# A change to a kernel

A Trainium2 kernel in raw Bass. Each change is traced through the code before it is run; then its result is given, and at the end why.

## The inputs

From the reference program:

~~~python
D_MODEL = 1024
BATCH = 1
SEQ = 2048
DEPTH = 1
GRID_W = 64
CTX_LEN = 256
DN_HEADS = 4
DN_HEAD_DIM = 128
DN_WIDTH = DN_HEADS * DN_HEAD_DIM
DN_CHUNK = 64
DN_CONV_W = 3
HY_WIDTH = 256
HY_BANDS = 16
HY_EMB = 1 + 2 * HY_BANDS
HY_ORDER = 64
HY_CONV_W = 3
HY_TARGET = 1e-2
HY_FAST = 0.3
HY_SLOW = 1.5
SC_WIDTH = 256
SC_CONV_W = 3
N_BRANCH = 3
A_COLS = 4 * DN_WIDTH + 4 * DN_HEADS
B_OFF = A_COLS
C_OFF = B_OFF + 3 * HY_WIDTH
G_OFF = C_OFF + 3 * SC_WIDTH
N_IN = G_OFF + N_BRANCH * D_MODEL
N_EXPERTS = 16
CAPACITY_FACTOR = 2
EXPERT_FF = 768
NORM_EPS = 1e-6
kernel_name = "hybrid_deltanet_hyena_shortconv_ecmoe_diffusion"
~~~

The reference program's inputs, by name, type and shape:

~~~text
x: float32 [1, 2048, 1024]
c: float32 [1, 1024]
ctx: float32 [1, 256, 1024]
c_ctx: float32 [1024]
ada_w: float32 [1, 1024, 6144]
ada_b: float32 [1, 6144]
norm1_g: float32 [1, 1024]
norm2_g: float32 [1, 1024]
w_in: float32 [1, 1024, 6672]
dn_conv_w: float32 [1, 3, 1536]
dn_a_log: float32 [1, 2, 4]
dn_dt_bias: float32 [1, 2, 4]
dn_norm_g: float32 [1, 128]
hy_conv_w: float32 [1, 3, 768]
hy_conv_b: float32 [1, 768]
hy_w1: float32 [1, 33, 64]
hy_b1: float32 [1, 64]
hy_w2: float32 [1, 64, 64]
hy_b2: float32 [1, 64]
hy_w3: float32 [1, 64, 512]
hy_freq: float32 [1, 64]
hy_d_bias: float32 [1, 256]
sc_conv_w: float32 [1, 3, 256]
w_branch_a: float32 [1, 512, 1024]
w_branch_b: float32 [1, 256, 1024]
w_branch_c: float32 [1, 256, 1024]
w_out: float32 [1, 1024, 1024]
router_w: float32 [1, 1024, 16]
exp_w_gate: float32 [1, 16, 1024, 768]
exp_w_up: float32 [1, 16, 1024, 768]
exp_w_down: float32 [1, 16, 768, 1024]
final_norm_g: float32 [1024]
~~~

## The kernel

This version passes the check below. Parts that the changes do not touch are left out, as marked.

~~~python
import math
from contextlib import ExitStack
import numpy as np
import concourse.bass as bass
from concourse import mybir
F32 = mybir.dt.float32
U32 = mybir.dt.uint32
ALU = mybir.AluOpType
ACT = mybir.ActivationFunctionType
AXX = mybir.AxisListType.X
ds = bass.ds
P = 128
D = 1024
KD = D // P
# ... lines 15 to 19 left out
HEADS, HD = 4, 128
# ... lines 21 to 26 left out
NCH = 20
# ... lines 28 to 34 left out
NE, CAP, FF = 16, 256, 768
# ... lines 36 to 44 left out
def shape_tables():
# ... lines 46 to 48 left out
    tri = np.stack([ui, li, su, sl], 1).astype(np.float32)
# ... lines 50 to 93 left out
    earlier = lambda half: ((p[:, None, None] % NE == e) & (p[:, None, None] // NE + 8 * half < t)).reshape(P, 17 * NE)
# ... lines 95 to 101 left out
def build(nc, A, out, stop=99):
# ... lines 103 to 115 left out
    with ExitStack() as top:
# ... lines 117 to 124 left out
        def sbt(stack, name, shape, dt=F32):
            return stack.enter_context(nc.sbuf_tensor(name, shape, dt))
# ... lines 127 to 140 left out
        gst = top.enter_context(ExitStack())
# ... lines 142 to 148 left out
        with ExitStack() as st:
# ... lines 150 to 173 left out
            with nc.Block() as block:
# ... lines 175 to 216 left out
                def _(act):
# ... lines 218 to 256 left out
                    def to_hT(g):
                        tiles, off, s = groups[g]
# ... lines 259 to 290 left out
                def _(dve):
# ... lines 292 to 354 left out
                    def to_hT(g):
                        tiles, off, s = groups[g]
# ... lines 357 to 435 left out
        g_all = sbt(gst, "g_all", [P, NCH, 8])
        beta = sbt(gst, "beta", [P, NCH, 8])
        egc = sbt(gst, "egc", [P, NCH, 8])
# ... lines 439 to 444 stand in the diff
        NQ = len(quads)
        with_ctx = lambda Q: quads[Q][0] == 0 and quads[Q][2] < 3
        units, first = [], []
        for Q, (tp, hp, kind) in enumerate(quads):
            first.append(len(units))
# ... lines 450 to 452 left out
        NG = len(units)
        first.append(NG)
        quad_of = [Q for Q in range(NQ) for g in range(first[Q], first[Q + 1])]
        ctx_no = {Q: i for i, Q in enumerate(Q for Q in range(NQ) if with_ctx(Q))}
        width = lambda n: CTX if n == 0 else TW
        normed_units = [g for g, u in enumerate(units) if u[1] in (0, 1)]
        turned_units = [g for g, u in enumerate(units) if u[1] in (1, 2)]
        conv_units = [g for g, u in enumerate(units) if u[1] < 3]
# ... lines 461 to 469 stand in the diff
            cb, cx = sbt(st, "cb_d", [P, 3, TW]), sbt(st, "cx", [P, 2, CTX])
            tmp = sbt(st, "tmp", [P, TB, TW])
            sg = sbt(st, "sg", [P, TB, TW])
            yb = sbt(st, "yb", [P, YB, TW])
            s2 = sbt(st, "s2", [P, SB, TW])
            nat = sbt(st, "nat", [P, NTB, TW])
            wg = sbt(st, "wg", [P, KD, 16])
            gl, gT_all = sbt(st, "gl", [P, NCH, 16]), sbt(st, "gT", [NCH * 4, 2, TW])
# ... lines 478 to 483 stand in the diff
            GD_DONE, CHAIN_AT, SUMS_AT = 22, 1, 2
            raw_in = [raw_in0] + [sem(f"raw_in{k}_d") for k in range(1, RW)]
            p1_mm, p5_mm, u2_mm, y_mm, u3_mm, z_mm, c21_mm, cx_mm = [sem(n + "_d") for n in ("p1_mm", "p5_mm", "u2_mm", "y_mm", "u3_mm", "z_mm", "c21_mm", "cx_mm")]
            s1_ok, s2_ok, s3_ok, s4_ok, t1_ok, t2_ok, t3_ok, t4_ok = [sem(n + "_d") for n in ("s1_ok", "s2_ok", "s3_ok", "s4_ok", "t1_ok", "t2_ok", "t3_ok", "t4_ok")]
            p1s_ok, p5s_ok, u2s_ok, c11_ok, c22_ok, c12_ok, cx_ok = [sem(n + "_d") for n in ("p1s_ok", "p5s_ok", "u2s_ok", "c11_ok", "c22_ok", "c12_ok", "cx_ok")]
            conv1, conv2, conv3 = sem("conv1"), sem("conv2"), sem("conv3")
            clamp_ok, sig1, sig2, sig3 = sem("clamp_ok"), sem("sig1"), sem("sig2"), sem("sig3")
            y_ok, sq_ok, sum_mm, rn1, rn2 = sem("y_ok"), sem("sq_ok"), sem("sum_mm"), sem("rn1"), sem("rn2")
            yn_ok, tr_mm, nat_ok = sem("yn_ok"), sem("tr_mm"), sem("nat_ok")
            yb_st, nat_st = [sem(f"yb_st{b}") for b in range(YB)], [sem(f"nat_st{b}") for b in range(NTB)]
            X, Y, Z = lambda Q: PS[Q % 2], PS[2], PS[3]
            def weights(Q):
                return raw_d0 if Q % RW == 0 else raw[:, Q % RW - 1]
# ... lines 497 to 500 left out
            def source(g):
                Q, i = quad_of[g], g - first[quad_of[g]]
# ... lines 503 to 505 left out
            def released(eng, g):
                if units[g][1] < 3:
                    eng.wait_ge(conv3, conv_no[g] + 1)
                else:
                    eng.wait_ge(conv1, g + 1)
# ... lines 511 to 515 left out
            def yb_stored(g):
                return 16 * sum(len(places(v)) for v in range(g % YB, g + 1, YB) if units[v][1] != 2)
            def nat_stored(r):
                return 16 * sum(len(places(turned_units[v])) for v in range(r % NTB, r + 1, NTB))
            def in_turn(Q):
# ... lines 521 to 527 stand in the diff
                        tp, hp, kind = quads[Q]
                        c0 = kind * DNW + hp * 2 * P
                        sp.dma_start(weights(Q)[:, :, :], A["w_in"][0, :, c0:c0 + 2 * P].rearrange("(k p) c -> p k c", p=P)).then_inc(raw_in[Q % RW], 16)
                    def store(g):
                        h, kind, n = units[g]
                        w = width(n)
                        chunks = w // P
                        if kind in (0, 1):
                            sp.wait_ge(yn_ok, norm_no[g] + 1)
                        if kind == 3:
                            sp.wait_ge(y_ok, g + 1)
                        if kind != 2:
                            dst = (qT_d, kT_d, None, sz_d)[kind]
                            for c in places(g):
                                sp.dma_start(dst[c:c + chunks, :, h, :].rearrange("c p t -> p c t"),
                                             yb[:, g % YB, 0:w].rearrange("p (c t) -> p c t", t=P)).then_inc(yb_st[g % YB], 16)
                        if kind in (1, 2):
                            r = turn_no[g]
                            dst = (None, kN_d, vN_d)[kind]
                            sp.wait_ge(nat_ok, r + 1)
                            for c in places(g):
                                sp.dma_start(dst[c:c + chunks, :, h, :].rearrange("c p t -> p c t"),
                                             nat[:, r % NTB, 0:w].rearrange("p (c t) -> p c t", t=P)).then_inc(nat_st[r % NTB], 16)
# ... lines 551 to 553 left out
                    sp.dma_start(tri[:, :, :], A["t_tri"]).then_inc(gw_in, 16)
                    for r in range(4):
                        sp.dma_start(ti_d[r].rearrange("(p c) -> p c", p=P), A["t_zero"]).then_inc(img_ok, 16)
                    for Q in range(1, RW):
                        load(Q)
                    done = 0
                    for Q in range(NQ):
                        while done < first[Q] - 4:
                            store(done)
                            done += 1
# ... lines 564 to 566 left out
                        if Q + RW < NQ:
                            sp.wait_ge(c21_mm, Q + 1)
# ... lines 569 to 581 stand in the diff
                        for k in range(4):
                            mm = pe.matmul(bank[:, :], lhs[:, k, :], rhs[:, k, :], start=first and k == 0, stop=k == 3, skip_group_check=not first)
                        return mm
                    def gate_rows(n):
                        off, w = gate_groups[n]
# ... lines 587 to 590 left out
                        for k in range(KD):
                            last = pe.matmul(PS[6 + n % 2][0:16, 0:w], wg[:, k, :], h_of(k, off, w), start=(k == 0), stop=(k == KD - 1))
                        last.then_inc(rows_mm, 1)
                    def gate_turn(n):
                        off, w = gate_groups[n]
                        pe.wait_ge(rows_cp, n + 1)
                        for j in range(w // P):
                            c = off // P + j
                            last = pe.transpose(PS[5][:, c * 16:(c + 1) * 16], gT[0:16, n % 2, j * P:(j + 1) * P], eye[0:16, 0:16])
                        last.then_inc(gates_tr, 1)
                    def gate_sums():
                        pe.wait_ge(gd, GD_DONE)
                        pe.wait_ge(gw_in, 48)
                        pe.wait_ge(c11_ok, SUMS_AT)
                        if SUMS_AT - 1 in ctx_no:
                            pe.wait_ge(cx_ok, ctx_no[SUMS_AT - 1] + 1)
# ... lines 607 to 611 left out
                    def gate_rows_of_sums():
                        pe.wait_ge(c11_ok, SUMS_AT + 1)
                        if SUMS_AT in ctx_no:
                            pe.wait_ge(cx_ok, ctx_no[SUMS_AT] + 1)
# ... lines 616 to 619 left out
                    def context(Q):
                        pe.wait_ge(c11_ok, Q + 1)
# ... lines 622 to 624 left out
                        last.then_inc(cx_mm, 1)
                    def norm_sum(g):
# ... lines 627 to 630 left out
                        if q >= 2:
                            pe.wait_ge(rn1, q - 1)
                        pe.matmul(PS[4 + q % 2][:, 0:w], ones[:, :], s2[:, q % SB, 0:w], start=True, stop=True).then_inc(sum_mm, 1)
                    def turn(g):
# ... lines 635 to 639 left out
                        if r >= 2:
                            pe.wait_ge(nat_ok, r - 1)
# ... lines 642 to 644 left out
                    def behind(slots):
                        for s in slots:
                            if s - 3 in norm_no:
                                norm_sum(s - 3)
                            if s - 5 in turn_no:
                                turn(s - 5)
                    for Q in range(NQ):
                        p = quads[Q][0]
                        late = in_turn(Q)
                        pe.wait_ge(raw_in[Q % RW], 16 * (Q // RW + 1))
# ... lines 655 to 662 left out
                        if Q >= 1:
                            pe.wait_ge(c12_ok, Q)
# ... lines 665 to 680 left out
                        if Q >= 1:
                            pe.wait_ge(c11_ok, Q)
                        if Q - 1 in ctx_no:
                            pe.wait_ge(cx_ok, ctx_no[Q - 1] + 1)
# ... lines 685 to 700 left out
                        behind([first[Q]])
# ... lines 702 to 708 left out
                        product(X(Q), w(Q, 1, 1), T4, False).then_inc(c21_mm, 1)
                        if Q == 0:
                            gate_turn(4)
# ... lines 712 to 718 stand in the diff
                    def kept(dst, bank, mm, used, ok, Q):
                        act.wait_ge(mm, Q + 1)
# ... lines 721 to 732 left out
                    def gate_exps():
                        act.wait_ge(sums_mm, 1)
                        for i, dst in enumerate((egc, egc, erest, erest, etot, etot)):
# ... lines 736 to 744 left out
                    def context(Q):
                        act.wait_ge(cx_mm, ctx_no[Q] + 1)
# ... lines 747 to 750 left out
                    def centre(g):
# ... lines 752 to 754 left out
                        if i < 4:
                            act.wait_ge((c11_ok, c22_ok, c12_ok, c21_mm)[i], Q + 1)
                        else:
                            act.wait_ge(cx_ok, ctx_no[Q] + 1)
                        if g >= TB:
                            act.wait_ge(y_ok, g - TB + 1)
                        if kind < 3:
                            col = R_DNW + 12 + kind * 4 + h
                            act.activation(tmp[:, g % TB, 0:w], source(g)[:, 0:w], ACT.Copy, scale=cols[:, col:col + 1]).then_inc(conv1, 1)
                        else:
                            act.activation(tmp[:, g % TB, 0:w], source(g)[:, 0:w], ACT.Copy).then_inc(conv1, 1)
# ... lines 766 to 774 left out
                    def square(g):
# ... lines 776 to 779 left out
                        act.activation(s2[:, q % SB, 0:w], yb[:, g % YB, 0:w], ACT.Square).then_inc(sq_ok, 1)
                    def root(g):
                        q, w = norm_no[g], width(units[g][2])
                        act.wait_ge(sum_mm, q + 1)
                        act.activation(s2[:, q % SB, 0:w], PS[4 + q % 2][:, 0:w], ACT.Ln, bias=epst[:, 0:1]).then_inc(rn1, 1)
                        act.wait_ge(rn1, q + 1)
                        act.activation(s2[:, q % SB, 0:w], s2[:, q % SB, 0:w], ACT.Exp, scale=-0.5).then_inc(rn2, 1)
                    def to_nat(g):
                        r, w = turn_no[g], width(units[g][2])
                        act.wait_ge(tr_mm, r + 1)
                        if r >= NTB:
                            act.wait_ge(nat_st[r % NTB], nat_stored(r - NTB))
                        act.activation(nat[:, r % NTB, 0:w], PS[6 + r % 2][:, 0:w], ACT.Copy).then_inc(nat_ok, 1)
                    def behind(slots):
                        for s in slots:
                            if s < NG:
                                centre(s)
                            if s - 6 in turn_no:
                                to_nat(s - 6)
                            if 1 <= s <= NG:
                                logistic(s - 1)
                            if s - 4 in norm_no:
                                root(s - 4)
                            if s - 1 in norm_no:
                                square(s - 1)
                    def gate_rows(n):
                        off, w = gate_groups[n]
# ... lines 807 to 810 left out
                    for Q in range(NQ):
# ... lines 812 to 817 left out
                        behind(late[0])
# ... lines 819 to 825 left out
                        behind(late[1])
                        kept(u2s, X(Q), u2_mm, c12_ok, u2s_ok, Q)
# ... lines 828 to 830 left out
                        behind(late[2])
                        behind(late[3])
                        behind([first[Q]])
                        if Q == 0:
                            gate_rows(4)
# ... lines 836 to 842 stand in the diff
                        w = width(units[g][2])
                        if units[g][1] < 3:
                            pool.wait_ge(conv3, conv_no[g] + 1)
                        else:
                            pool.wait_ge(conv1, g + 1)
# ... lines 848 to 851 left out
                def _(dve):
                    def sum1(Q):
                        dve.wait_ge(raw_in[Q % RW], 16 * (Q // RW + 1))
# ... lines 855 to 884 left out
                    def token4(p):
                        dve.wait_ge(t2_ok, p + 1)
                        if p:
                            dve.wait_ge(c21_mm, NQ // 2)
# ... lines 889 to 895 left out
                    def conv(g):
# ... lines 897 to 903 left out
                        dve.wait_ge(conv1, g + 1)
# ... lines 905 to 907 left out
                        dve.scalar_tensor_tensor(t[:, :, 0:row - 1], p[:, :, 1:row], tap(2), t[:, :, 0:row - 1],
                                                 ALU.mult, ALU.add).then_inc(conv3, 1)
                    def silu(g):
# ... lines 911 to 913 left out
                        if v >= 0 and units[v][1] != 2:
                            dve.wait_ge(yb_st[v % YB], yb_stored(v))
                        if v in turn_no:
                            dve.wait_ge(tr_mm, turn_no[v] + 1)
                        dve.tensor_tensor(yb[:, g % YB, 0:w], tmp[:, g % TB, 0:w], sg[:, g % TB, 0:w], ALU.mult).then_inc(y_ok, 1)
# ... lines 919 to 924 left out
                    def behind(slots):
                        for s in slots:
                            if s in conv_no:
                                conv(s)
                            if 1 <= s <= NG:
                                silu(s - 1)
                            if s - 4 in norm_no:
                                normed(s - 4)
# ... lines 933 to 971 left out
                    for Q in range(NQ):
# ... lines 973 to 980 left out
                        behind(late[0])
# ... lines 982 to 985 left out
                        behind(late[1])
# ... lines 987 to 990 left out
                        behind(late[2])
                        summed(Q, 0, Y, y_mm, p1s, p1s_ok, c11_ok)
                        behind(late[3])
# ... lines 994 to 996 left out
                        behind([first[Q]])
                        summed(Q, 2, Z, z_mm, u2s, u2s_ok, c12_ok)
# ... lines 999 to 1007 stand in the diff
        gm = far(mst, "gm", [P, 10, P])
        hst = top.enter_context(ExitStack())
        raw_h = far(hst, "raw_h", [P, 2, KD, 2 * P])
        raw_h_in, g_in = sem("raw_h_in"), sem("g_in")
        with ExitStack() as st:
            NL = len(LEVELS)
# ... lines 1014 to 1027 stand in the diff
            nb = [shared[:, r * 256:(r + 1) * 256] for r in range(2)]
            raw_u = [shared[64:128, 512 + r * 256:512 + (r + 1) * 256] for r in range(2)]
            prod, unit = sbt(st, "prod", [P, 64]), shared[:, 1024:1280]
# ... lines 1031 to 1033 left out
            at_ok, n_ok, nc_ok, inv, neg_ok = sem("at_ok"), sem("n_ok"), sem("nc_ok"), sem("inv"), sem("neg_ok")
# ... lines 1035 to 1037 left out
            TR_mm, v_ok, upd_mm, out_mm, sx_ok, s_ok, o_ok = sem("TR_mm"), sem("v_ok"), sem("upd_mm"), sem("out_mm"), sem("sx_ok"), sem("s_ok"), sem("o_ok")
            heads = range(HEADS)
            b4 = lambda bank: PS[bank][:, :].rearrange("p (h c) -> p h c", c=P)
            mask4 = lambda m: m.unsqueeze(1).to_broadcast([P, HEADS, P])
            def mixed(v, b, h, n, first):
                at = v[:, first, h, :]
                step = (1 - 2 * first) * HEADS * P + b
                return bass.AP(at.tensor, at.offset, [list(at.ap[0]), [2 * b, n * P // (2 * b)], [step, 2], [1, b]])
            nth = lambda s, d: 2 * s + d + 1
            level = lambda m, l: NL * m + l + 1
            chunk = lambda s, d: s if d == 0 else NCH - 1 - s
# ... lines 1049 to 1055 stand in the diff
            ROWS = 16
            INV = 3 + 2 * (ROWS - 2) + 1
# ... lines 1058 to 1082 left out
                if half == 1:
                    link(eng.tensor_copy(grid(Tb[64:128, b % 2, 1, :]), turned_grid(t[64:128, :])))
# ... lines 1085 to 1092 stand in the diff
                    padded = lambda v: v.rearrange("(q r) -> q r", r=BLK)[:, 0:ROWS * P].rearrange("q (i c) -> q i c", c=P)
                    def load_front(f):
                        if f >= 2:
# ... lines 1096 to 1101 stand in the diff
                        return cr_d[2 * d + half, c * 8 + d * 4:c * 8 + d * 4 + 4]
                    def load_sums(f):
                        for d in range(2):
                            if f >= AHEAD:
                                sp.wait_ge(Em_ok, nth(0 if f == AHEAD else f - 1, d))
                            sp.dma_start(cum_rows(f, d), sums_of(f, d).rearrange("h t -> (h t)").unsqueeze(0).to_broadcast([P, HEADS * P])).then_inc(cum_sem(f), 16)
                    def load_keys(s):
                        for d in range(2):
                            if s >= 2:
                                sp.wait_ge(q_mm, nth(s - 2, d))
                            sp.dma_start(kT[:, s % 2, d], chunked(kT_d, s, d)).then_inc(ldk[s % 2], 16)
                            sp.dma_start(qT[:, s % 2, d], chunked(qT_d, s, d)).then_inc(ldk[s % 2], 16)
                    def load_values(s):
                        for d in range(2):
                            if s >= 2:
                                sp.wait_ge(upd_mm, nth(s - 2, d))
                            sp.dma_start(kN[:, s % 2, d], chunked(kN_d, s, d)).then_inc(ldv[s % 2], 16)
                            sp.dma_start(vN[:, s % 2, d], chunked(vN_d, s, d)).then_inc(ldv[s % 2], 16)
                    def store_gram(f):
                        sp.wait_ge(nc_ok, f + 1)
                        sp.dma_start(nc_d[f].rearrange("(h r) -> h r", r=8 * BLK)[:, 0:P * P].rearrange("h (s c) -> s h c", c=P), Nc[:, f % AHEAD]).then_inc(nc_st[f % 2], 16)
# ... lines 1123 to 1139 left out
                    def load_inverse(m):
# ... lines 1141 to 1143 left out
                        sp.dma_start(T[:, m % 2].rearrange("p d h t -> p (d h) t"),
                                     ti_d[m % 4].rearrange("(e r) -> e r", r=8 * BLK)[:, 0:P * P].rearrange("e (c t) -> c e t", t=P)).then_inc(t_in[m % 2], 16)
                    def store_output(s):
# ... lines 1147 to 1156 stand in the diff
                    load_sums(2)
                    load_sums(3)
                    store_gram(0)
# ... lines 1160 to 1166 stand in the diff
                    store_blocks(0)
                    load_inverse(0)
# ... lines 1169 to 1171 left out
                    load_sums(4)
                    load_front(4)
                    for s in range(STEPS):
# ... lines 1175 to 1181 left out
                        if s + AHEAD + 1 < STEPS:
                            load_sums(s + AHEAD + 1)
                            load_front(s + AHEAD + 1)
# ... lines 1185 to 1191 left out
                        if s == STEPS - AHEAD:
                            for q in range(2):
                                c0 = B_OFF + q * HW
                                sp.wait_ge(kq_mm, nth(STEPS - 1, 1))
# ... lines 1196 to 1203 left out
                def _(pe):
                    def mm4(bank, lhsT, rhs):
                        for h in heads:
                            last = pe.matmul(b4(bank)[:, h, :], lhsT[:, h, :], rhs[:, h, :], start=True, stop=True)
# ... lines 1208 to 1225 stand in the diff
                            pe.wait_ge(at_ok, nth(f, 0))
                        mm4(front_bank(f, 3 + d), kF[:, f % 2, d], qF[:, f % 2, d]).then_inc(kq_mm, 1)
                    def merge_inner(m, l):
                        v, b = T[:, m % 2], LEVELS[l]
# ... lines 1230 to 1236 left out
                        for h in heads:
                            last = pe.matmul(b4(0)[:, h, :], Nc[:, m % AHEAD, h, :], mixed(v, b, h, 1, 0), start=True, stop=True)
                        last.then_inc(P_mm, 1)
                        pe.wait_ge(Tq_ok, level(m, l))
                        for h in heads:
                            last = pe.transpose(b4(1)[:, h, :], Tq[:, h, :], eye[:, :])
                        last.then_inc(T_tr, 1)
                    def merge_outer(m, l):
                        pe.wait_ge(P_ok, level(m, l))
                        pe.wait_ge(TT_ok, level(m, l))
                        mm4(2, TTm, E1).then_inc(U_mm, 1)
# ... lines 1248 to 1253 left out
                    def key_state(s, d):
                        if s >= 1:
                            pe.wait_ge(o_ok, nth(s - 1, d))
                        pe.wait_ge(s_ok, nth(s, d))
                        pe.wait_ge(ldk[s % 2], 64 * (s // 2 + 1))
                        mm4(4 + 2 * d, kT[:, s % 2, d], S[:, d]).then_inc(k_mm, 1)
                    def query_state(s, d):
                        mm4(5 + 2 * d, qT[:, s % 2, d], S[:, d]).then_inc(q_mm, 1)
                    def corrected(s, d):
                        pe.wait_ge(r_ok, nth(s, d))
                        pe.wait_ge(fin_ok, 2 * s + 2)
                        mm4(4 + 2 * d, TTF[:, d], R[:, d]).then_inc(TR_mm, 1)
                    def state_update(s, d):
                        pe.wait_ge(v_ok, nth(s, d))
                        pe.wait_ge(kd_ok, nth(s, d))
                        pe.wait_ge(o1_ok, nth(s, d))
                        mm4(5 + 2 * d, kN[:, s % 2, d], V[:, d]).then_inc(upd_mm, 1)
                    def output(s, d):
                        mm4(4 + 2 * d, attn(s, d), V[:, d]).then_inc(out_mm, 1)
                    for f in range(2):
                        for d in range(2):
                            key_product(f, d)
# ... lines 1276 to 1281 stand in the diff
                        for d in range(2):
                            query_product(f, d)
                    pe.wait_ge(nc_ok, AHEAD - 1)
                    merge_inner(0, 0)
                    merge_outer(0, 0)
                    pe.wait_ge(at_ok, nth(AHEAD - 1, 1))
# ... lines 1288 to 1295 left out
                    for s in range(STEPS):
                        f, m = s + AHEAD, s + 1
# ... lines 1298 to 1328 left out
                            query_product(f, 1)
                        if merging:
# ... lines 1331 to 1337 stand in the diff
                            act.wait_ge(out_mm, nth(f - DEEP, d))
                        for h in heads:
                            last = act.activation(attn(f, d)[:, h, :], cum_rows(f, d)[:, h, :], ACT.Exp, bias=column(ncum, f, d, h))
                        last.then_inc(Em_ok, 1)
                    def weighted(s, d):
                        act.wait_ge(TR_mm, nth(s, d))
                        for h in heads:
                            last = act.activation(V[:, d, h, :], b4(4 + 2 * d)[:, h, :], ACT.Copy, scale=column(beta, s, d, h))
                        last.then_inc(v_ok, 1)
                    def other_halves(m, l):
# ... lines 1348 to 1352 left out
                        act.activation(Tq[:, :, :].rearrange("p h (n t b) -> p (h n) t b", t=2, b=b), mixed(T[:, m % 2], b, 0, HEADS, 1), ACT.Copy).then_inc(Tq_ok, 1)
                    def turned(m, l):
                        act.wait_ge(T_tr, level(m, l))
                        act.activation(TTm[:, :, :].rearrange("p h c -> p (h c)"), PS[1][:, :], ACT.Copy).then_inc(TT_ok, 1)
                    def finished(m):
                        act.wait_ge(F_tr, m + 1)
                        for d in range(2):
                            act.activation(TTF[:, d].rearrange("p h c -> p (h c)"), PS[d][:, :], ACT.Copy).then_inc(fin_ok, 1)
                    def scaled(s, d):
                        act.wait_ge(q_mm, nth(s, d))
                        if s >= 2:
                            act.wait_ge(o_st[s % 2], 32 * (s // 2))
# ... lines 1365 to 1371 stand in the diff
                        other_halves(0, l)
                        turned(0, l)
                    for s in range(STEPS):
                        f, m = s + AHEAD, s + 1
                        if f < STEPS:
                            for d in range(2):
                                decay(f, d)
# ... lines 1379 to 1391 left out
                def _(pool):
                    def masked(f, d):
                        pool.wait_ge(cum_sem(f), cum_loads(f))
                        if f == 2 and d == 0:
                            pool.wait_ge(neg_ok, 1)
                        pool.tensor_tensor(cum_rows(f, d), cum_rows(f, d), mask4(off[:, d, :]), ALU.add).then_inc(cm_ok, 1)
                    def decayed_keys(s):
                        for d in range(2):
                            pool.wait_ge(ldv[s % 2], 64 * (s // 2 + 1))
                            pool.tensor_tensor(kN[:, s % 2, d], kN[:, s % 2, d], per_token(erest, s, d), ALU.mult).then_inc(kd_ok, 1)
                    def decayed_state(s, d):
                        pool.wait_ge(q_mm, nth(s, d))
                        pool.tensor_tensor(S[:, d], S[:, d], per_token(etot, s, d), ALU.mult).then_inc(sx_ok, 1)
# ... lines 1405 to 1410 left out
                    for d in range(2):
                        masked(AHEAD, d)
                    solve(pool, 1, 0)
                    for s in range(STEPS):
                        f = s + AHEAD
# ... lines 1416 to 1423 left out
                            decayed_keys(s + 1)
                        if s % 2 and f < STEPS:
# ... lines 1426 to 1435 stand in the diff
                        dve.tensor_tensor(cum_rows(f, d), cum_rows(f, d), mask4(off[:, d, :]), ALU.add).then_inc(cm_ok, 1)
                    def gram(f, d):
                        dve.wait_ge(kk_mm, nth(f, d))
                        dve.wait_ge(Em_ok, nth(f, d))
                        if d and f >= 1:
                            dve.wait_ge(nc_ok, f)
                        dst = N2[:, :, :] if d else Nc[:, f % AHEAD]
                        for h in heads:
                            last = dve.scalar_tensor_tensor(dst[:, h, :], attn(f, d)[:, h, :], column(beta, f, d, h), b4(front_bank(f, 1 + d))[:, h, :], ALU.mult, ALU.mult)
                        last.then_inc(n_ok, 1)
                    def gram_sum(f):
                        dve.wait_ge(n_ok, nth(f, 1))
                        dve.tensor_tensor(Nc[:, f % AHEAD], Nc[:, f % AHEAD], N2[:, :, :], ALU.add).then_inc(nc_ok, 1)
                    def attention(f, d):
                        dve.wait_ge(kq_mm, nth(f, d))
                        dve.tensor_tensor(attn(f, d), attn(f, d), b4(front_bank(f, 3 + d)), ALU.mult).then_inc(at_ok, 1)
                    def rest(s, d):
                        dve.wait_ge(k_mm, nth(s, d))
                        dve.wait_ge(ldv[s % 2], 64 * (s // 2 + 1))
                        if s == 0 and d == 0:
                            dve.wait_ge(neg_ok, 2)
# ... lines 1457 to 1459 left out
                    def state_added(s, d):
                        dve.wait_ge(upd_mm, nth(s, d))
                        dve.wait_ge(sx_ok, nth(s, d))
                        dve.tensor_tensor(S[:, d], S[:, d], b4(5 + 2 * d), ALU.add).then_inc(s_ok, 1)
                    def output_added(s, d):
                        dve.wait_ge(out_mm, nth(s, d))
                        dve.wait_ge(o1_ok, nth(s, d))
                        dve.tensor_tensor(O[:, s % 2, d], O[:, s % 2, d], b4(4 + 2 * d), ALU.add).then_inc(o_ok, 1)
                    def crossed(m, l):
                        dve.wait_ge(P_mm, level(m, l))
                        dve.tensor_tensor(E1[:, :, :], b4(0), mask4(lv[:, l, :]), ALU.mult).then_inc(P_ok, 1)
                    def joined(m, l):
                        b = LEVELS[l]
                        dve.wait_ge(U_mm, level(m, l))
                        t = mixed(T[:, m % 2], b, 0, HEADS, 0)
                        dve.tensor_tensor(t, t, PS[2][:, :].rearrange("p (n t b) -> p n t b", t=2, b=b), ALU.subtract).then_inc(up_ok, 1)
                    def front(f):
                        for d in range(2):
                            gram(f, d)
# ... lines 1479 to 1484 stand in the diff
                    for f in range(2):
                        for d in range(2):
                            gram(f, d)
                        gram_sum(f)
# ... lines 1489 to 1494 stand in the diff
                    front(AHEAD - 1)
                    for l in range(NL):
                        crossed(0, l)
                        joined(0, l)
                    for s in range(STEPS):
                        f, m = s + AHEAD, s + 1
# ... lines 1501 to 1524 left out
                            crossed(m, 2)
                        if ahead:
# ... lines 1527 to 1532 stand in the diff
        recycle()
        yst = top.enter_context(ExitStack())
        x0T = sbt(yst, "x0T", [P, 2, SEQ])
        ycT = sbt(yst, "ycT", [P, 2, SEQ])
        zT = sbt(yst, "zT", [P, 2, SEQ])
        with ExitStack() as st:
            raw = raw_h
# ... lines 1540 to 1543 left out
            def load_filter(eng, buf, b, done):
                rows = h_d.rearrange("(q m) c -> q m c", m=PAIRS)
                eng.dma_start(buf[0:64], rows[:, NB * b:NB * (b + 1), 0:HW]).then_inc(done, 16)
                for j in range(NB):
                    eng.dma_start(buf[64:P, j, :], rows[:, -(NB * b + j) % PAIRS, HW:2 * HW]).then_inc(done, 16)
# ... lines 1549 to 1554 left out
            p1_mm, p5_mm, c11_mm, u2_mm, c12_mm, u3_mm, c21_mm = [sem(n + "_h") for n in ("p1_mm", "p5_mm", "c11_mm", "u2_mm", "c12_mm", "u3_mm", "c21_mm")]
            s1_ok, s2_ok, s3_ok, s4_ok, t1_ok, t2_ok, t3_ok, t4_ok = [sem(n + "_h") for n in ("s1_ok", "s2_ok", "s3_ok", "s4_ok", "t1_ok", "t2_ok", "t3_ok", "t4_ok")]
            p1s_ok, p5s_ok, u2s_ok, c11_ok, c12_ok, c22_ok, x_free = [sem(n + "_h") for n in ("p1s_ok", "p5s_ok", "u2s_ok", "c11_ok", "c12_ok", "c22_ok", "x_free")]
            prod_ok, mid_ok, tap_ok, post_ok, z_tr, znat_ok = [sem(n + "_h") for n in ("prod_ok", "mid_ok", "tap_ok", "post_ok", "z_tr", "znat_ok")]
            quads = [(p, kind) for p in range(2) for kind in range(6)]
            NQ, QP = 12, 6
# ... lines 1561 to 1595 left out
            with nc.Block() as block:
                @block.sync
                def _(sp):
                    def load_raw(q):
                        c0 = B_OFF + quads[q][1] * HW
                        sp.dma_start(raw[:, q % 2], A["w_in"][0, :, c0:c0 + HW].rearrange("(k p) c -> p k c", p=P)).then_inc(raw_in[q % 2], 16)
# ... lines 1602 to 1612 left out
                    for q in range(1, NQ + 1):
                        p, kind = quads[q - 1]
                        if q + 1 < NQ:
                            sp.wait_ge(c21_mm, q)
                            load_raw(q + 1)
                        if q + 1 == NQ:
                            sp.wait_ge(c21_mm, q)
# ... lines 1620 to 1631 left out
                def _(pe):
# ... lines 1633 to 1650 left out
                    for q in range(NQ):
# ... lines 1652 to 1659 left out
                        if q >= 1:
                            pe.wait_ge(c12_ok, q)
# ... lines 1662 to 1669 left out
                        if q >= 1:
                            pe.wait_ge(c11_ok, q)
# ... lines 1672 to 1689 left out
                        product(X(q), w(q, 1, 1), T4, False).then_inc(c21_mm, 1)
                @block.scalar
                def _(act):
# ... lines 1693 to 1701 left out
                    def middle(q, i):
# ... lines 1703 to 1712 left out
                        act.wait_ge((c11_ok, c12_ok, c22_ok, c21_mm)[i], q + 1)
# ... lines 1714 to 1755 left out
                def _(dve):
# ... lines 1757 to 1772 left out
                    def product_of(q, i):
                        if quads[q][1] != 5:
                            return
                        if i == 3:
                            dve.wait_ge(c21_mm, q + 1)
# ... lines 1778 to 1976 left out
        TILES = SEQ // P
# ... lines 1978 to 1982 left out
        with ExitStack() as st:
# ... lines 1984 to 1995 left out
            with nc.Block() as block:
# ... lines 1997 to 2054 left out
                def _(act):
                    act.preload_act_table_set("natural_log_exp_and_others")
                    def store(m):
                        v = m % 2
                        act.wait_ge(c_mm, m + 1)
                        if m >= 2:
                            act.wait_ge(c_st[v], 16 * (m // 2))
                        act.activation(bk[:, v, :], PS[6 + v][:, :], ACT.Copy).then_inc(c_cp, 1)
                        act.wait_ge(c_cp, m + 1)
                        act.dma_start(fb_d[2 * m:2 * m + 2].rearrange("k r n c -> (r n) k c"), bk[:, v, :].rearrange("p (k c) -> p k c", k=2)).then_inc(c_st[v], 16)
# ... lines 2065 to 2229 left out
        with ExitStack() as st:
            raw = raw_w
# ... lines 2232 to 2238 left out
            p1_mm, p5_mm, c11_mm, u2_mm, c12_mm, u3_mm, c21_mm, o_mm = [sem(n) for n in ("p1_mm", "p5_mm", "c11_mm", "u2_mm", "c12_mm", "u3_mm", "c21_mm", "o_mm")]
            s1_ok, s2_ok, s3_ok, s4_ok = [sem(n) for n in ("s1_ok", "s2_ok", "s3_ok", "s4_ok")]
            t1_ok, t2_ok, t3_ok, t4_ok = [sem(n) for n in ("t1_ok", "t2_ok", "t3_ok", "t4_ok")]
            p1s_ok, p5s_ok, u2s_ok, c11_ok, c12_ok, c22_ok = [sem(n) for n in ("p1s_ok", "p5s_ok", "u2s_ok", "c11_ok", "c12_ok", "c22_ok")]
            sg_ok, pr_ok, add_ok = [[sem(f"{n}{i}") for i in range(4)] for n in ("sg_ok", "pr_ok", "add_ok")]
            quads = [(p, cp, j) for p in range(2) for cp in range(KD // 2) for j in range(3)]
            NQ = len(quads)
# ... lines 2246 to 2253 left out
            O = lambda q, i: PS[6 + i % 2]
# ... lines 2255 to 2507 left out
        with ExitStack() as st:
# ... lines 2509 to 2520 left out
            p1_mm, p5_mm, c11_mm, u2_mm, c12_mm, u3_mm, c21_mm = [sem(n + "_o") for n in ("p1_mm", "p5_mm", "c11_mm", "u2_mm", "c12_mm", "u3_mm", "c21_mm")]
            s1_ok, s2_ok, s3_ok, s4_ok = [sem(n + "_o") for n in ("s1_ok", "s2_ok", "s3_ok", "s4_ok")]
            t4_ok = sem("t4_ok_o")
            p1s_ok, p5s_ok, u2s_ok, c11_ok, c12_ok, c22_ok, c21_ok, xa_ok = [sem(n + "_o") for n in ("p1s_ok", "p5s_ok", "u2s_ok", "c11_ok", "c12_ok", "c22_ok", "c21_ok", "xa_ok")]
# ... lines 2525 to 2781 left out
        with ExitStack() as st:
# ... lines 2783 to 2793 left out
            raw = sbt(st, "raw_e", [P, 4, KD * FF])
# ... lines 2795 to 2804 left out
            p1_mm, p5_mm, u2_mm, y_mm, u3_mm, z_mm, c21_mm = [sem(n + "_e") for n in ("p1_mm", "p5_mm", "u2_mm", "y_mm", "u3_mm", "z_mm", "c21_mm")]
            s1_ok, s2_ok, s3_ok, s4_ok, first_ok = [sem(n + "_e") for n in ("s1_ok", "s2_ok", "s3_ok", "s4_ok", "first_ok")]
            p1s_ok, p5s_ok, u2s_ok, c11_ok, c22_ok, c12_ok, x_free = [sem(n + "_e") for n in ("p1s_ok", "p5s_ok", "u2s_ok", "c11_ok", "c22_ok", "c12_ok", "x_free")]
# ... lines 2808 to 2814 left out
            n_in, n_sq, n_ln, n_rt, n_ok, n_st, d_mm = [sem(f"tok_in{t}") for t in range(TILES)], sem("n_sq"), sem("n_ln"), sem("n_rt"), sem("n_ok_x"), sem("n_st"), sem("d_mm_x")
# ... lines 2816 to 3455 left out
~~~

## The check

Each version is built for the chip and then run in the instruction-level simulator with its race detector on. The run must end, and the outputs must be finite and agree with the reference within bounds. A version can fail by a data race, a semaphore race, a deadlock, NaN or inf, wrong values, a read of memory that it has not written, or a refusal by the build. The simulator fills memory that was never written with NaN and refuses most reads of bytes that still belong to an earlier tile.

## Change 1, to the kernel above

~~~diff
--- before.py
+++ after.py
@@ -439,6 +439,7 @@
         erest = sbt(gst, "erest", [P, NCH, 8])
         etot = sbt(gst, "etot", [P, NCH, 8])
         ncum = sbt(gst, "ncum", [P, NCH, 8])
+        off = sbt(gst, "off", [P, 2, P])
         tri = sbt(gst, "tri", [P, 4, P])
         UI, LI, SU, SL = range(4)
         quads = [(tp, hp, kind) for tp in range(2) for hp in range(2) for kind in range(4)]
@@ -461,9 +462,11 @@
         norm_no = {g: q for q, g in enumerate(normed_units)}
         turn_no = {g: r for r, g in enumerate(turned_units)}
         conv_no = {g: c for c, g in enumerate(conv_units)}
+        joint = ExitStack()
+        block = joint.enter_context(nc.Block())
+        late_units = {}
         with ExitStack() as st:
             TB, YB, SB, NTB, RW = 3, 7, 4, 3, 3
-            raw = sbt(st, "raw_d", [P, RW - 1, KD, 2 * P])
             S1, S2, S3, S4 = [sbt(st, n, [P, 4, P]) for n in ("S1_d", "S2_d", "S3_d", "S4_d")]
             T1, T2, T3, T4 = [sbt(st, n, [P, 4, TW]) for n in ("T1_d", "T2_d", "T3_d", "T4_d")]
             p1s, p5s, u2s = [sbt(st, n, [P, TW]) for n in ("p1s_d", "p5s_d", "u2s_d")]
@@ -478,6 +481,7 @@
             gT = gT_all[0:16]
             dtb, alog = sbt(st, "dtb", [P, 8]), sbt(st, "alog", [P, 8])
             gx, ge, gt = [sbt(st, n, [P, NCH, 8]) for n in ("gx", "ge", "gt")]
+            raw = sbt(st, "raw_d", [P, RW - 1, KD, 2 * P])
             crs = gT_all[:, 0, :].rearrange("r (i t) -> r i t", i=4)
             wg_in, gw_in, rows_mm, rows_cp, gates_tr = sem("wg_in"), sem("gw_in"), sem("rows_mm"), sem("rows_cp"), sem("gates_tr")
             gd, ga, sums_mm, sums_ok = sem("gd"), sem("ga"), sem("sums_mm"), sem("sums_ok")
@@ -521,7 +525,7 @@
                 late = list(range(first[Q - 1] + 2, first[Q])) if Q else []
                 return (late[0:1], late[1:2], late[2:3], late[3:4]) if len(late) == 4 else (late[0:1], [], late[1:2], [])
             gate_groups = [(0, CTX)] + [(CTX + g * TW, TW) for g in range(NT)]
-            with nc.Block() as block:
+            with ExitStack():
                 @block.sync
                 def _(sp):
                     def load(Q):
@@ -569,13 +573,12 @@
                             if with_ctx(Q):
                                 sp.wait_ge(cx_mm, ctx_no[Q] + 1)
                             load(Q + RW)
-                    while done < NG:
-                        store(done)
-                        done += 1
-                    for b in range(YB):
-                        sp.wait_ge(yb_st[b], yb_stored(max(v for v in range(b, NG, YB))))
-                    for b in range(NTB):
-                        sp.wait_ge(nat_st[b], nat_stored(max(v for v in range(b, len(turned_units), NTB))))
+                    def stored():
+                        for b in range(YB):
+                            sp.wait_ge(yb_st[b], yb_stored(max(v for v in range(b, NG, YB))))
+                        for b in range(NTB):
+                            sp.wait_ge(nat_st[b], nat_stored(max(v for v in range(b, len(turned_units), NTB))))
+                    late_units["store"], late_units["first"], late_units["stored"] = store, done, stored
                 @block.tensor
                 def _(pe):
                     def product(bank, lhs, rhs, first):
@@ -712,7 +715,7 @@
                         behind([first[Q] + 1])
                         if with_ctx(Q):
                             context(Q)
-                    behind(range(first[NQ - 1] + 2, NG + 5))
+                    late_units["pe"] = lambda: behind(range(first[NQ - 1] + 2, NG + 5))
                 @block.scalar
                 def _(act):
                     act.preload_act_table_set("natural_log_exp_and_others")
@@ -836,7 +839,7 @@
                         behind([first[Q] + 1])
                         if with_ctx(Q):
                             context(Q)
-                    behind(range(first[NQ - 1] + 2, NG + 6))
+                    late_units["act"] = lambda: behind(range(first[NQ - 1] + 2, NG + 6))
                 @block.gpsimd
                 def _(pool):
                     for g in range(NG):
@@ -999,9 +1002,7 @@
                         if Q + 1 < NQ:
                             sum4(Q + 1)
                         behind([first[Q] + 1])
-                    behind(range(first[NQ - 1] + 2, NG + 4))
-        if stop == 4:
-            return
+                    late_units["dve"] = lambda: behind(range(first[NQ - 1] + 2, NG + 4))
         dst.close()
         far = lambda stack, name, shape: stack.enter_context(nc.sbuf_tensor(name, shape, F32, side="right"))
         mst = top.enter_context(ExitStack())
@@ -1014,14 +1015,14 @@
             AHEAD, DEEP = 4, 5
             lv = sbt(st, "lv", [P, NL, P])
             big = lambda name, n: sbt(st, name, [P, n, HEADS, P])
-            kT, qT, kN, vN = [sbt(st, n, [P, 2, 2, HEADS, P]) for n in ("kT", "qT", "kN", "vN")]
             kF, qF = [raw_h[:, i].rearrange("p k c -> p (k c)").rearrange("p (r d h t) -> p r d h t", r=2, d=2, t=P) for i in range(2)]
-            AT6, Nc, T = big("AT", 6), big("Nc", AHEAD), sbt(st, "T", [P, 2, 2, HEADS, P])
+            AT6, Nc, N2 = big("AT", 6), big("Nc", AHEAD), sbt(st, "N2", [P, HEADS, P])
             AT4 = hTc[:, :, :].rearrange("p k c -> p (k c)").rearrange("p (n h t) -> p n h t", n=4, t=P)
             at_bufs = [AT4[:, n] for n in range(4)] + [AT6[:, n] for n in range(6)]
-            CR, TTF, S, R, V, O = big("CR", 2), big("TTF", 2), big("S", 2), big("R", 2), big("V", 2), sbt(st, "O", [P, 2, 2, HEADS, P])
-            N2, E1, Tq, TTm = [sbt(st, n, [P, HEADS, P]) for n in ("N2", "E1", "Tq", "TTm")]
-            off = sbt(st, "off", [P, 2, P])
+            CR, R, S, O, TTF = big("CR", 2), big("R", 2), big("S", 2), sbt(st, "O", [P, 2, 2, HEADS, P]), big("TTF", 2)
+            kT, qT, kN, vN, T = [sbt(st, n, [P, 2, 2, HEADS, P]) for n in ("kT", "qT", "kN", "vN", "T")]
+            V = big("V", 2)
+            E1, Tq, TTm = [sbt(st, n, [P, HEADS, P]) for n in ("E1", "Tq", "TTm")]
             Tb = sbt(st, "Tb", [P, 2, 2, 256])
             negc = sbt(st, "negc", [P, NCH, 8])
             shared = gm[:, :, :].rearrange("p k c -> p (k c)")
@@ -1049,7 +1050,7 @@
             per_token = lambda v, s, d: v[:, chunk(s, d), d * 4:d * 4 + 4].unsqueeze(2).to_broadcast([P, HEADS, P])
             column = lambda v, s, d, h: v[:, chunk(s, d), d * 4 + h:d * 4 + h + 1]
             attn = lambda s, d: at_bufs[s % DEEP * 2 + d]
-            cum_rows = lambda f, d: (CR[:, d], R[:, d], V[:, d], O[:, 1, d])[f if f < AHEAD else 0]
+            cum_rows = lambda f, d: attn(f, d) if f < 2 else R[:, d] if f == 3 else CR[:, d]
             cum_sem = lambda f: cr_in[f // 2 if f < AHEAD else f % 2]
             cum_loads = lambda f: 64 if f < AHEAD else 64 + 32 * ((f - AHEAD) // 2 + 1)
             HALF = 8
@@ -1085,8 +1086,8 @@
             def front_bank(f, what):
                 if f >= AHEAD:
                     return 3
-                return ((0, 1, 2, 3, 4), (5, 6, 7, 3, 4))[f % 2][what]
-            with nc.Block() as block:
+                return ((0, 4, 5, 2, 3), (0, 4, 5, 2, 3), (0, 0, 1, 6, 7), (0, 4, 5, 6, 7))[f][what]
+            with ExitStack():
                 @block.sync
                 def _(sp):
                     chunked = lambda src, s, d: src[chunk(s, d)]
@@ -1096,6 +1097,9 @@
                             sp.wait_ge(kq_mm, nth(f - 2, 1))
                         for d in range(2):
                             sp.dma_start(kF[:, f % 2, d], chunked(kT_d, f, d)).then_inc(ldf[f % 2], 16)
+                        if f == 1:
+                            sp.wait_ge(c21_mm, NQ)
+                        for d in range(2):
                             sp.dma_start(qF[:, f % 2, d], chunked(qT_d, f, d)).then_inc(ldf[f % 2], 16)
                     def sums_of(f, d):
                         half, c = divmod(chunk(f, d), NCH // 2)
@@ -1147,10 +1151,13 @@
                         for d in range(2):
                             sp.wait_ge(o_ok, nth(s, d))
                             sp.dma_start(chunked(o_d[d], s, d), O[:, s % 2, d]).then_inc(o_st[s % 2], 16)
+                    unit_store = late_units["store"]
                     sp.wait_ge(img_ok, 80)
+                    sp.wait_ge(cx_mm, len(ctx_no))
                     load_sums(0)
+                    load_sums(1)
+                    sp.wait_ge(c21_mm, NQ - 1)
                     load_front(0)
-                    load_sums(1)
                     load_front(1)
                     sp.dma_start(lv[:, :, :], A["t_lv"]).then_inc(lv_in, 16)
                     sp.dma_start(unit.rearrange("q (i c) -> q i c", c=ROWS), A["t_eye"][0:ROWS, 0:ROWS].unsqueeze(0).to_broadcast([P, ROWS, ROWS])).then_inc(lv_in, 16)
@@ -1160,7 +1167,10 @@
                     store_gram(1)
                     load_blocks(0)
                     load_front(2)
+                    for g in range(late_units["first"], NG):
+                        unit_store(g)
                     load_front(3)
+                    late_units["stored"]()
                     load_keys(0)
                     load_values(0)
                     store_gram(2)
@@ -1208,18 +1218,25 @@
                         return last
                     def key_product(f, d):
                         pe.wait_ge(ldf[f % 2], 64 * (f // 2 + 1))
-                        if f < AHEAD:
-                            if f >= 2:
-                                pe.wait_ge(n_ok, nth(f - 2, d))
+                        if f == 0:
+                            pe.wait_ge(rn1, len(normed_units))
+                        elif f == 2:
+                            pe.wait_ge(conv1, NG)
+                            pe.wait_ge(conv3, len(conv_units))
+                        elif f < AHEAD:
+                            pe.wait_ge(n_ok, nth(f // 2, d))
                         elif d == 0:
                             pe.wait_ge(at_ok, nth(f - 1, 1))
                         else:
                             pe.wait_ge(n_ok, nth(f, 0))
                         mm4(front_bank(f, 1 + d), kF[:, f % 2, d], kF[:, f % 2, d]).then_inc(kk_mm, 1)
                     def query_product(f, d):
-                        if f < AHEAD:
-                            if f >= 1:
-                                pe.wait_ge(at_ok, nth(f - 1, d))
+                        if f == 0:
+                            pe.wait_ge((c11_ok, c12_ok)[d], NQ)
+                        elif f == 2:
+                            pe.wait_ge(nat_ok, len(turned_units))
+                        elif f < AHEAD:
+                            pe.wait_ge(at_ok, nth(f - 1, d))
                         elif d == 0:
                             pe.wait_ge(n_ok, nth(f, 1))
                         else:
@@ -1276,6 +1293,7 @@
                     for f in range(2):
                         for d in range(2):
                             query_product(f, d)
+                    late_units["pe"]()
                     for f in range(2, AHEAD):
                         for d in range(2):
                             key_product(f, d)
@@ -1331,7 +1349,6 @@
                             merge_outer(m, 2)
                 @block.scalar
                 def _(act):
-                    act.preload_act_table_set("natural_log_exp_and_others")
                     def decay(f, d):
                         act.wait_ge(cm_ok, nth(f, d))
                         if f >= DEEP:
@@ -1365,7 +1382,11 @@
                         for h in heads:
                             last = act.activation(O[:, s % 2, d, h, :], b4(5 + 2 * d)[:, h, :], ACT.Copy, scale=column(egc, s, d, h))
                         last.then_inc(o1_ok, 1)
-                    for f in range(AHEAD):
+                    for f in range(2):
+                        for d in range(2):
+                            decay(f, d)
+                    late_units["act"]()
+                    for f in range(2, AHEAD):
                         for d in range(2):
                             decay(f, d)
                     for l in range(NL):
@@ -1426,10 +1447,6 @@
                             solve(pool, (s + 3) // 2, 0)
                 @block.vector
                 def _(dve):
-                    for d in range(2):
-                        dve.memset(S[:, d], 0.0).then_inc(s_ok, 1)
-                    dve.tensor_scalar(off[:, :, :], tri[:, UI:UI + 2, :], -1.0, 1e30, ALU.add, ALU.mult).then_inc(neg_ok, 1)
-                    dve.tensor_scalar(negc[:, :, :], egc[:, :, :], -1.0, None, ALU.mult).then_inc(neg_ok, 1)
                     def masked(f, d):
                         dve.wait_ge(cum_sem(f), cum_loads(f))
                         dve.wait_ge(neg_ok, 1)
@@ -1479,6 +1496,7 @@
                         gram_sum(f)
                         for d in range(2):
                             attention(f, d)
+                    dve.tensor_scalar(off[:, :, :], tri[:, UI:UI + 2, :], -1.0, 1e30, ALU.add, ALU.mult).then_inc(neg_ok, 1)
                     for f in range(2):
                         for d in range(2):
                             masked(f, d)
@@ -1489,6 +1507,11 @@
                     for f in range(2):
                         for d in range(2):
                             attention(f, d)
+                    late_units["dve"]()
+                    dve.wait_ge(c21_mm, NQ)
+                    for d in range(2):
+                        dve.memset(S[:, d], 0.0).then_inc(s_ok, 1)
+                    dve.tensor_scalar(negc[:, :, :], egc[:, :, :], -1.0, None, ALU.mult).then_inc(neg_ok, 1)
                     solve(dve, 0, 0)
                     solve(dve, 0, 1)
                     front(2)
@@ -1527,6 +1550,7 @@
                             attention(f, 1)
                         if merging:
                             joined(m, 2)
+        joint.close()
         if stop == 5:
             return
         gst.close()
~~~

### Trace

1. The hunks in order:
- `off` moves to `gst`.
- One `joint` Block now spans both stages. `raw` moves to the end of the first stage's tiles.
- SP's last stores and all its `yb_st`/`nat_st` waits become `late_units`. The tails of PE, ACT and DVE become lambdas.
- The second stage's tiles are reordered, and `cum_rows` uses `attn(f,d)`, R and CR.
- `front_bank` gets new banks for f = 0..3.
- `load_front` waits on `c21_mm`. SP's opening waits on `img_ok`, `cx_mm` and `c21_mm`, and the late stores follow `load_front(2)`.
- PE waits on `rn1`, `conv1`, `conv3`, `nat_ok`, `c11_ok` and `c12_ok`.
- The ACT preload is removed. The DVE memset of S, `off` and `negc` move.

2. Unit counts. Quads with tp=0 hold 6,6,6,4 units for each hp (44), and tp=1 quads hold 4 each (32), taking the context pair as the two extra units. So NG=76, NQ=16, first[13]=64, first[14]=68 and first[15]=72. Kinds 0 and 1 end at unit 67, and turned units end at 71. The main loops reach slot 73.

3. Do the late units' SBUF tiles survive? The first stage's offsets in KiB are S 0-8, T 8-40, p1s/p5s/u2s 40-46, cb 46-52, cx 52-54, tmp 54-60, sg 60-66, yb 66-80, s2 80-88 and nat 88-94. In the second stage lv is 0-1.5 (taking NL=3), AT6 to 13.5, Nc to 21.5, N2 to 23.5, CR to 27.5, R to 31.5, S to 35.5, O to 43.5, TTF to 47.5, kT to 55.5, qT to 63.5, kN to 71.5, vN to 79.5, T to 87.5 and V to 91.5. The early tiles lv through R lie in S1..T3, whose last readers come before the final product on PE. lv, CR and R are loaded after `load_front(1)` has waited `c21_mm, NQ`. Gram writes follow `kk_mm`, which follows every product on PE. kT and later tiles are loaded after `late_units["stored"]()`, which needs every last store to have landed. This closes.

4. The right side. `load_front(0)` waits `c21_mm, NQ - 1`, so quads 13 and 14 have finished reading `raw`. Quad 15 reads raw_d0 because 15 % 3 = 0. Only qF for f=1 and gm wait for NQ, which fits raw_d0's 8 KiB lying over gm's 5 KiB and the tail of qF slot 1. The placement of raw_d0 is left out. Nothing printed contradicts it.

5. `cum_rows` for f=0,1 is the four AT4 buffers in hTc. `sp.wait_ge(cx_mm, len(ctx_no))` covers the last context product. The shared count is 64 on `cr_in[0]`, which four loads of 16 meet exactly, so it closes.

6. PSUM. `key_product(0,d)` writes banks 4 and 5 after `rn1` reaches all normed units; root(67) is at slot 71, inside the main loop. Queries 0 write banks 2 and 3 after `c11_ok`/`c12_ok` NQ. Late turns use banks 6 and 7. Unit 75's source is tied to `c21_mm` and so to bank 1 (X(15)); `key_product(2)`, on banks 0 and 1, waits `conv1, NG` and all of `conv3`. Query 2 on banks 6 and 7 waits `nat_ok` for all. `key_product(3)` waits `n_ok, nth(1,d)`, the last reader of banks 4 and 5. Merge banks 0 and 1 follow `nc_ok` 3. Bank 2 follows at_ok of f=2, which is later than attention(1). These close.

7. Is there a cycle? SP's loop at Q=15 stores units up to 67. store(67) needs `to_nat(67)` at slot 73, which is in ACT's main loop. The late `to_nat(71)` needs unit 68's store, issued after `store_gram(1)` and `load_front(2)`. Those need gram(1) and query(0), both placed before the late calls. silu(75) reuses the slot of unit 68, kind 2, and waits only on `tr_mm`. The body of `load_blocks(0)` is left out. No cycle shows in the printed lines.

8. `neg_ok` still rises first for `off`, then for `negc`. S is zeroed before `s_ok`, and `off` is written before `masked(0,0)`. Both stages preload the same activation set, so the removed preload leaves it active.

9. DRAM is next. Before the change, SP ended the first stage with waits on every `yb_st` and `nat_st`, so all of qT_d and kT_d had landed. Those waits now sit in `stored()`, after `load_front(0)` to `load_front(3)`. What does `load_front(0)` read? `chunked(kT_d, f, d)` is `src[chunk(s, d)]`, so d=1 reads chunk NCH-1-0 = 19, all heads. That chunk belongs to the tp=1 units: quads 12 and 13, units 60..67, write its heads 2 and 3.

10. Which wait makes the stores of units 64..67 complete before that read? SP's own printed waits are `img_ok` 80, `cx_mm`, the `c21_mm` counts and the `yn_ok`/`y_ok`/`nat_ok` of issue. None is a `yb_st`. `nat_ok` for unit 67 shows that its transposed copy exists, not that yb reached kT_d. The `yb_st` waits are in DVE's silu: unit 66's slot is waited by silu(73) and unit 67's by silu(74). Those run in slots 74 and 75, inside `late_units["dve"]()`, after gram and attention have used the loaded data. So they cannot order the load.

11. Both stores and loads are issued from SP. Does that order them? The Trainium skill's DMA page says that two DMAs through the same engine or queue are not ordered, that a later one can read stale bytes, and that only the full completion semaphore orders them. Four units share the two heads and two 512-token spans of quad 13, so two of 64..67 cover chunk 19, and at least one is 66 or 67 if the four follow the sources c11, c22, c12, c21. `load_front(1)` reads chunk 18 with the same gap; its `c21_mm, NQ` wait comes after the kF loads. Three hidden lines precede `if Q + RW < NQ`; they run before the Q=15 load test and are unlikely to hold this wait. `img_ok` 80 covers only the four zero stores and one further increment.

12. Forecast: SBUF reuse, banks, counts and late ordering hold on the printed lines. The first fault expected is the read of kT_d chunk 19 by `load_front(0)` beside the unfinished store of unit 66 or 67, two DRAM accesses that nothing orders. The values may well come out right, since the store is issued somewhat earlier, so a race report is more likely than wrong numbers. The remaining doubt is how the detector treats DMAs of one queue and what the hidden SP lines hold.

Verdict before the run: it fails with a data race (chance of passing: 36 in 100).

### Result

The version passed the check. It also gave the right result on a Trainium2 chip.

## Why change 1 passed

A near version failed with a data race:

~~~text
PsumBankConflict: PSUM bank conflict (core 0): PE WRITE(bank0) and the earlier DVE READ(bank0) both use PSUM bank 0, partitions 0-31, and nothing orders them: the earlier instruction is DVE instruction #536 and engine PE is only synchronized with DVE instructions through #532.
[cut]
~~~

From that version to this one:

~~~diff
--- before.py
+++ after.py
@@ -1087,5 +1087,5 @@
                 if f >= AHEAD:
                     return 3
-                return ((0, 4, 5, 2, 3), (0, 0, 1, 6, 7))[f // 2][what]
+                return ((0, 4, 5, 2, 3), (0, 4, 5, 2, 3), (0, 0, 1, 6, 7), (0, 4, 5, 6, 7))[f][what]
             with ExitStack():
                 @block.sync
@@ -1225,5 +1225,5 @@
                             pe.wait_ge(conv3, len(conv_units))
                         elif f < AHEAD:
-                            pe.wait_ge(n_ok, nth(f - 1, d))
+                            pe.wait_ge(n_ok, nth(f // 2, d))
                         elif d == 0:
                             pe.wait_ge(at_ok, nth(f - 1, 1))
~~~

The tightest place is PSUM bank 0 when the first merge starts. On the printed lines, the last DVE counts that PE waits for before `merge_inner(0, 0)` writes `b4(0)` are `at_ok` 6, in `query_product(3, 1)`, and `pe.wait_ge(nc_ok, AHEAD - 1)`, a count of 3. They cover `gram_sum(2)`, `attention(2, 1)` and every earlier DVE instruction, not `gram(3, 0)` in `front(AHEAD - 1)`.

The near version's row `(0, 0, 1, 6, 7)` served f = 2 and f = 3, so `gram(3, 0)` read bank 0 while the merge could write it. The message fits: PE write, DVE read, bank 0, and PE synchronized only through #532. Likely #532 is `attention(2, 1)` and #536 the fourth and last head of `gram(3, 0)`.

Here row 3 is `(0, 4, 5, 6, 7)`. The last readers of banks 4 and 5 are `gram(1, d)`, and `pe.wait_ge(n_ok, nth(f // 2, d))` with f = 3 asks for 3 + d, exactly those. Bank 0 then holds only f = 2's product, read before `nc_ok` reaches 3. `pe.wait_ge(at_ok, nth(AHEAD - 1, 1))` keeps the later state products off banks 4 and 5 until `gram(3, d)` is over.

The deciding rule, that two engines in one bank and partitions need an order, is in the message and in the Trainium skill's PSUM page.

The trace in hindsight. Step 9 went wrong: "That chunk belongs to the tp=1 units". The chunk layout was assumed. SEQ gives 16 chunks and CTX 2, yet `NCH = 20`, and `store` writes `for c in places(g)`. So the context likely stands at both ends, and chunks 0, 1, 18 and 19 come from tp=0 quads, stored long before.

Step 9 also miscounts: quad 12 is kind 0 and writes qT_d; only quad 13, units 64 to 67, writes kT_d there. Step 11 repeats the assumed layout when it lets two of units 64 to 67 cover chunk 19 and gives chunk 18 "the same gap", and the forecast of step 12 rests on it.

The first front load of late tokens is `load_front(2)`, chunk 17, which no step tested. It waits for `kq_mm`, which follows completed `ldf` loads issued after those stores. Step 11 cited only the page's warning; the same page says a semaphore increment lands after every earlier write of its SDMA engine, across queues. With 128 partitions all 16 engines likely take part, which supports that order on the chip; how the checker derives it is not shown.

Step 6's bank findings stand, though it did not set `gram(3, 0)` against the merge.

To carry over. When two stages are overlapped, map each DRAM chunk to the unit that stores it before calling a race, and for each PSUM bank compare the next writer's wait count with the last reader, including front work still queued after the counted instruction.
